# A change to a kernel

A Trainium2 kernel in raw Bass. Each change is traced through the code before it is run; then its result is given, and at the end why.

## The inputs

From the reference program:

~~~python
D_MODEL = 1024
BATCH = 1
SEQ = 256
DEPTH = 1
POOL_WINDOWS = (2, 4, 8, 16)
POOL_WIDTH = D_MODEL // 2
POOL_GROUP = POOL_WIDTH // len(POOL_WINDOWS)
HEAD_DIM = 64
ATTN_GROUPS = ((128, 1), (512, 4), (2048, 16))
HEADS_PER_GROUP = 4
N_HEADS = HEADS_PER_GROUP * len(ATTN_GROUPS)
ATTN_WIDTH = N_HEADS * HEAD_DIM
ATTN_OUT_WIDTH = HEADS_PER_GROUP * HEAD_DIM
ATTN_BLOCK = 128
ROT_DIM = HEAD_DIM // 4
ROPE_THETA = 500000.0
N_BRANCHES = 2
IN_WIDTH = POOL_WIDTH + 3 * ATTN_WIDTH + N_BRANCHES * D_MODEL
N_EXPERTS = 32
TOP_K = 4
D_EXPERT = D_MODEL
SWIGLU_ALPHA = 1.702
SWIGLU_LIMIT = 7.0
MOE_BLOCK = 256
DN_ALPHA = (2.0 * DEPTH) ** 0.25
DN_BETA = (8.0 * DEPTH) ** -0.25
LN_EPS = 1e-5
NEG_INF = -1e30
kernel_name = "hybrid_pool_dilated_attn_moe_deepnorm_adaln"
_drawn_inputs = setup_inputs
def setup_inputs(seed: int = 0) -> dict:
    key = jax.random.key(seed)
    ks = jax.random.split(key, 26)
    nrm = lambda k, shape, s: jax.random.normal(k, shape, jnp.float32) * s
    Dd, L = D_MODEL, DEPTH
    G = len(POOL_WINDOWS)
    x = jax.random.normal(ks[0], (BATCH, SEQ, Dd), jnp.float32)
    c = jax.random.normal(ks[1], (BATCH, Dd), jnp.float32)
    offs = jax.random.randint(ks[2], (BATCH, 1), 0, 4096, jnp.int32)
    positions = (jnp.arange(SEQ, dtype=jnp.int32)[None, :] + offs).astype(jnp.int32)
    return {
        "x": x,
        "c": c,
        "positions": positions,
        "w_ada": nrm(ks[3], (L, Dd, 6 * Dd), 0.1 * Dd ** -0.5),
        "b_ada": nrm(ks[4], (L, 6 * Dd), 0.01),
        "w_in": nrm(ks[5], (L, Dd, IN_WIDTH), Dd ** -0.5),
        "pool_w": nrm(ks[6], (L, G, POOL_GROUP, POOL_GROUP), POOL_GROUP ** -0.5),
        "pool_scale": 1.0 + nrm(ks[7], (L, POOL_WIDTH), 0.1),
        "w_pool_out": nrm(ks[8], (L, POOL_WIDTH, Dd), POOL_WIDTH ** -0.5),
        "w_attn_out": nrm(ks[9], (L, ATTN_OUT_WIDTH, Dd), ATTN_OUT_WIDTH ** -0.5),
        "w_o": nrm(ks[10], (L, Dd, Dd), DN_BETA * Dd ** -0.5),
        "ln1_g": 1.0 + nrm(ks[11], (L, Dd), 0.02),
        "ln1_b": nrm(ks[12], (L, Dd), 0.02),
        "w_router": nrm(ks[13], (L, Dd, N_EXPERTS), Dd ** -0.5),
        "b_router": nrm(ks[14], (L, N_EXPERTS), 0.01),
        "w_gate": nrm(ks[15], (L, N_EXPERTS, Dd, D_EXPERT), Dd ** -0.5),
        "b_gate": nrm(ks[16], (L, N_EXPERTS, D_EXPERT), 0.01),
        "w_up": nrm(ks[17], (L, N_EXPERTS, Dd, D_EXPERT), Dd ** -0.5),
        "b_up": nrm(ks[18], (L, N_EXPERTS, D_EXPERT), 0.01),
        "w_down": nrm(ks[19], (L, N_EXPERTS, D_EXPERT, Dd), DN_BETA * D_EXPERT ** -0.5),
        "b_down": nrm(ks[20], (L, N_EXPERTS, Dd), 0.01),
        "ln2_g": 1.0 + nrm(ks[21], (L, Dd), 0.02),
        "ln2_b": nrm(ks[22], (L, Dd), 0.02),
    }
def setup_inputs(seed=0):
    import zlib
    import numpy as np
    out = dict(_drawn_inputs(seed))
    spreads = {}
    factors = {'b_router': 3.385,
     'b_gate': 22.614,
     'b_up': 33.017,
     'b_down': 8.0,
     'ln2_g': 7.593,
     'ln2_b': 7.795}
    for name, (base, spread) in spreads.items():
        noise = np.random.default_rng([zlib.crc32(name.encode()), seed]).standard_normal(out[name].shape)
        drawn = base * np.exp(spread * noise) if base else spread * noise
        out[name] = __import__('jax').numpy.asarray(drawn.astype(out[name].dtype))
    for name, factor in factors.items():
        out[name] = (out[name] * factor).astype(out[name].dtype)
    return out
~~~

## The kernel

This version passes the check below. Parts that the changes do not touch are left out, as marked.

~~~python
import math
from contextlib import ExitStack
import numpy as np
import concourse.bass as bass
from concourse import mybir
F32 = mybir.dt.float32
BF16 = mybir.dt.bfloat16
I32 = mybir.dt.int32
U32 = mybir.dt.uint32
ALU = mybir.AluOpType
ACT = mybir.ActivationFunctionType
AX = mybir.AxisListType
P = 128
D = 1024
S = 256
NT = S // P
KT = D // P
HALF = 512
POOL_WIDTH = D // 2
POOL_WINDOWS = (2, 4, 8, 16)
PG = len(POOL_WINDOWS)
HEAD_DIM = 64
GROUPS = ((128, 1), (512, 4), (2048, 16))
NG = len(GROUPS)
HEAD_SLOTS = 4
ATTN_WIDTH = NG * HEAD_SLOTS * HEAD_DIM
QT = ATTN_WIDTH // P
ROT_DIM = HEAD_DIM // 4
ROPE_THETA = 500000.0
NE = 32
TOP_K = 4
CAP = 64
CHUNKS = S // CAP - 1
SWIGLU_ALPHA = 1.702
SWIGLU_LIMIT = 7.0
DN_ALPHA = 2.0 ** 0.25
LN_EPS = 1e-5
NEG_INF = -1e30
SLOT = 4096
SLOTS = 8
FRONT_SLOTS = 6
EXTRA = 2
UNITS = 6
BODY = 4
TURNS = NE // BODY
DVE_KT = 6
FRONT = [("ada", 0), ("ada", 1), ("ada", 2), ("ada", 3), ("in", 1), ("in", 2), ("in", 3), ("ada", 4),
# ... lines 48 to 50 left out
IN_COLS = [(0, 512), (512, 1024), (1024, 1536), (1536, 2048), (2048, 2560), (2560, 2816)] + \
          [(2816 + 512 * j, 3328 + 512 * j) for j in range(4)]
SLOT_OF = {u: n % FRONT_SLOTS for n, u in enumerate(FRONT)}
TURN_OF = {u: n // FRONT_SLOTS + 1 for n, u in enumerate(FRONT)}
FILLS = [sum(n % FRONT_SLOTS == s for n in range(len(FRONT))) if s < FRONT_SLOTS else 0 for s in range(SLOTS)]
RING = [6, 7, 2, 3, 4, 5, 0, 1]
C_IDENT, C_PERM, C_TRI = 0, 128, 256
C_RANKS, C_EXPERTS, C_PICK, C_RCNT = 384, 448, 480, 512
C_FREQ, C_EPS, C_DROP1, C_DROP2, C_ONE = 576, 577, 578, 579, 580
N_CONST = 581
PADDED = NE + 2
TWO_PI_PARTS = []
# ... lines 63 to 67 left out
ROUND = 1.5 * 2.0 ** 23
# ... lines 69 to 99 left out
def layer_kernel(nc, x, c, positions, w_ada, b_ada, w_in, pool_w, pool_scale, w_pool_out, w_attn_out, w_o,
# ... lines 101 to 103 left out
    with ctx:
        def sb(name, shape, dt=F32):
            return ctx.enter_context(nc.sbuf_tensor(name, shape, dt))
        def sem(name):
            return ctx.enter_context(nc.semaphore(name))
# ... lines 109 to 122 left out
        def view(t, start, size, dt=F32, parts=P):
            a = t[0:parts, start:start + size]
            return a if dt is F32 else a.bitcast(dt)
# ... lines 126 to 166 left out
        top_n, top_s, top_r = (view(attn_region, 120 + 2 * k, 2) for k in range(3))
        terms = view(attn_region, 128, NT * TOP_K * NE).rearrange("p (t k e) -> p t k e", t=NT, k=TOP_K)
        weight = view(attn_region, 384, NT * PADDED).rearrange("p (t e) -> p t e", t=NT)
        rank1 = view(attn_region, 452, NT * PADDED).rearrange("p (t e) -> p t e", t=NT)
        chosen = view(attn_region, 520, 32, BF16).rearrange("p (t e) -> p t e", t=NT)
        b_router_sb = router_w[0:1, KT, :]
        tri_bf = view(attn_region, 584, 64, BF16)
        chosen_f = terms[:, :, 0, :]
        u2_parts = view(gate_region, 0, 3072, BF16).rearrange("p (m t n) -> p m t n", m=3, t=NT)
        y = view(gate_region, 3072, HALF)
        gate_min = view(gate_region, 3584, HALF)
        x_sel = view(feat_region, 0, 1024).rearrange("p (b k r) -> p b k r", b=2, k=KT)
        h = view(feat_region, 1024, HALF)
        h_t = view(feat_region, 1536, HALF).rearrange("p (c n) -> p c n", c=4)
        sig = view(acc_region, 0, HALF)
        up_c = view(acc_region, 512, HALF)
        scatter_t = view(ln_tok, 0, 512).rearrange("p (b t n) -> p b t n", b=2, t=NT)
        scatter = view(row_region, 0, NT * P).rearrange("p (t c r) -> p t c r", t=NT, c=2)
        pick_tok = view(row_region, 384, 128, BF16).rearrange("p (b t r) -> p b t r", b=2, t=NT)
        gate2_halves = view(row_region, 512, HALF)
        pick_bias = view(attn_region, 0, 64, BF16, parts=96).rearrange("p (b r) -> p b r", b=2)
        late_rank = view(attn_region, 648, 2).rearrange("p (t r) -> p t r", t=NT)
        scaled_ident = view(acc_region, 0, P)
        y_late = x_tok[:, 0, 0:HALF]
        ident = const[:, C_IDENT:C_IDENT + P]
        ranks = const[:, C_RANKS:C_RANKS + CAP]
        one = const[:, C_ONE:C_ONE + 1]
        eps = const[:, C_EPS:C_EPS + 1]
        bank = [ctx.enter_context(nc.psum_tensor(f"bank{b}", [P, HALF], F32)) for b in range(8)]
        T_BANKS = (4, 0, 1)
        G_BANK, U_BANK, Y_BANK, M_BANK = bank[4], bank[5], bank[6], bank[7]
        def slot(s):
            return ring[:, s * SLOT:(s + 1) * SLOT]
        def unit_view(u):
            s = slot(SLOT_OF[u])
            if u[0] in ("ada", "in"):
                n = HALF if u[0] == "ada" else IN_COLS[u[1]][1] - IN_COLS[u[1]][0]
                return s[:, 0:KT * n].rearrange("p (k n) -> p k n", k=KT)
            k = 2 if u[0] == "attn_out" else 4
            return s[:, 0:k * D].rearrange("p (k n) -> p k n", k=k)
        def unit_source(u):
            kind, j = u
            if kind == "ada":
                w = w_ada[0][:, HALF * j:HALF * (j + 1)]
            elif kind == "in":
                w = w_in[0][:, IN_COLS[j][0]:IN_COLS[j][1]]
            elif kind == "o":
                w = w_o[0][HALF * j:HALF * (j + 1), :]
            else:
                w = (w_attn_out if kind == "attn_out" else w_pool_out)[0]
            return w.rearrange("(k p) n -> p k n", p=P)
        expert_rows = [w[0].rearrange("e k n -> (e k) n") for w in (w_gate, w_up, w_down)]
        def expert_view(m):
            return slot(RING[m % SLOTS]).rearrange("p (k n) -> p k n", k=4)
# ... lines 221 to 223 left out
        def expert_source(expert, k):
            rows = expert_rows[k // 2][bass.ds(expert * D + HALF * (k % 2), HALF), :]
            return rows.rearrange("(p k) n -> p k n", k=4)
        def feature_cols(k):
            return slice(HALF * (k // 4) + k % 4, HALF * (k // 4 + 1), 4)
        ld_x, ld_c, ld_const, ld_masks = [sem("ld_x0"), sem("ld_x1")], sem("ld_c"), sem("ld_const"), sem("ld_masks")
# ... lines 230 to 232 left out
        pe_unit_used = sem("pe_unit_used")
# ... lines 234 to 295 left out
        misc_read = sem("misc_read")
# ... lines 297 to 299 left out
        h_ready = sem("h_ready")
        h_t_done = sem("h_t_done")
# ... lines 302 to 309 left out
        ovf_pe, ovf_act, ovf_dve = sem("ovf_pe"), sem("ovf_act"), sem("ovf_dve")
# ... lines 311 to 314 left out
        JOB_GATES = len(jobs)
        jobs += [(("in", 6 + n // 2), n % 2) for n in range(8)]
        JOB_POOL = len(jobs)
        def job_bank(n):
            return bank[6 + n % 2]
        def landed(eng, u):
            eng.wait_ge(slot_landed[SLOT_OF[u]], 16 * TURN_OF[u])
        block = ctx.enter_context(nc.Block())
        @block.sync
        def _(sp):
# ... lines 325 to 330 left out
            def wait_used(u):
                if u[0] == "ada" and u[1] < 4:
                    sp.wait_ge(acc_read, u[1] + 1)
                elif u[0] == "ada":
                    sp.wait_ge(acc_ready, u[1] + 1)
                elif u[0] == "in":
                    sp.wait_ge(job_done, max(n for n, (v, _) in enumerate(jobs) if v == u) + 1)
                elif u[0] == "o":
                    sp.wait_ge(mix_done, 2 * NT)
                else:
                    sp.wait_ge(branch_done, KT // 2)
# ... lines 342 to 353 left out
            def source(m):
                return expert_source(m // UNITS, m % UNITS)
# ... lines 356 to 363 left out
            for m in range(SLOTS + EXTRA, BODY * UNITS):
                before = m - EXTRA - SLOTS
                if before == SLOTS:
                    sp.wait_ge(pe_unit_used, SLOTS + 1)
                    for r, w in enumerate((ln2_g, ln2_b)):
                        sp.dma_start(ln_rows[:, r, :], w.to_broadcast([P, D])).then_inc(ld_ln2, 16)
                sp.wait_ge(pe_unit_used, before + 1 if before < SLOTS else before + EXTRA + 1)
                sp.dma_start(expert_view(m - EXTRA), source(m)) \
                  .then_inc(slot_landed[RING[(m - EXTRA) % SLOTS]], 16)
            with sp.Fori(1, TURNS) as i:
                for n in range(BODY * UNITS):
                    sp.wait_ge(pe_unit_used, i * (BODY * UNITS) + (n - SLOTS + 1))
                    sp.dma_start(expert_view(n - EXTRA), expert_source(i * BODY + n // UNITS, n % UNITS)) \
                      .then_inc(slot_landed[RING[(n - EXTRA) % SLOTS]], 16)
# ... lines 378 to 391 left out
        def _(act):
            act.dma_start(c_col, c[0].rearrange("(k p) -> p k", p=P), allow_slow_non_contiguous=True).then_inc(ld_c, 16)
            act.dma_start(const[:, :], const_table).then_inc(ld_const, 16)
            act.wait_ge(ld_c, 16)
            nc.scalar.activation(c_sig, c_col, ACT.Sigmoid).then_inc(sig_c_ready, 1)
            act.wait_ge(ld_const, 16)
            nc.scalar.activation(one_bf, one.to_broadcast([P, 2]), ACT.Copy)
            nc.scalar.activation(pick_rows, const[:, C_PICK:C_PICK + NE], ACT.Copy).then_inc(pick_ready, 1)
            for t in range(NT):
                act.wait_ge(moments_ready, t + 1)
# ... lines 402 to 408 left out
            act.dma_start(pool_scale_c, pool_scale[0].rearrange("(g d) -> d g", g=PG),
                          allow_slow_non_contiguous=True).then_inc(ld_pool, 16)
            act.dma_start(router_w[:, 0:KT, :], w_router[0].rearrange("(k p) e -> p k e", p=P)) \
               .then_inc(ld_router, 16)
# ... lines 413 to 418 left out
            def row(j, src=bank[5]):
                act.wait_ge(acc_read, j + 1)
                r = j - 4
                nc.scalar.activation(ada_rows[:, r // 2, (r % 2) * HALF:(r % 2 + 1) * HALF], src[:, :],
                                     ACT.Copy, bias=0.0 if r // 2 == 1 else 1.0).then_inc(row_ready, 1)
            def job(n):
                act.wait_ge(job_done, n + 1)
                src = job_bank(n)[:, :]
                pair = src.rearrange("p (j t) -> p j t", j=2)
                if n < 6:
                    nc.scalar.activation(qk[:, 2 * n:2 * n + 2, :], pair, ACT.Copy).then_inc(job_read, 1)
                elif n < 8:
                    nc.scalar.activation(v_tok[:, n - 6, 0:HALF], src, ACT.Copy).then_inc(job_read, 1)
                elif n == 8:
                    nc.scalar.activation(v_tok[:, :, HALF:ATTN_WIDTH], pair, ACT.Copy).then_inc(job_read, 1)
                elif n < JOB_GATES:
                    j = 2 * (n - 9)
                    nc.scalar.activation(xp_t[:, j:j + 2, :], pair, ACT.Copy).then_inc(job_read, 1)
                elif n < JOB_POOL:
                    j = 2 * (n - JOB_GATES)
# ... lines 439 to 491 left out
            def norm_std(t, k):
                act.wait_ge(moments_ready, 2 + 2 * t + k + 1)
                nc.scalar.activation(std[:, t:t + 1], moments[:, t, 1:2], ACT.Sqrt, bias=eps).then_inc(std_ready, 1)
            def u2_t_half(t, b):
                act.wait_ge(u2_t_done, 2 * t + b + 1)
                nc.scalar.activation(u_t[:, 4 * b:4 * b + 4, t * P:(t + 1) * P],
                                     bank[6 + b][:, :].rearrange("p (k t) -> p k t", k=4),
                                     ACT.Copy).then_inc(u2_t_ready, 1)
            def part(t, m):
                if (t, m) == (1, 1):
                    act.wait_ge(rest_dve_ready, 1)
                elif m > 0:
                    act.wait_ge(rest_ready, (1, 2, 0, 3)[2 * t + m - 1])
                nc.scalar.activation(u2_parts[:, m, t, :], u2[:, t, :], ACT.Copy).then_inc(part_ready, 1)
            def top_exp(t):
                act.wait_ge(top_ready, t + 1)
                nc.scalar.activation(top_e[:, t, :], top_v[:, t, 0:TOP_K], ACT.Exp, bias=top_n[:, t:t + 1],
                                     accum_out=top_s[:, t:t + 1]).then_inc(top_exp_ready, 1)
# ... lines 510 to 517 left out
            row(11, bank[3])
            nc.scalar.activation(scaled_ident, ident, ACT.Copy, scale=DN_ALPHA).then_inc(scaled_ready, 1)
            act.wait_ge(row_ready, 8)
            for hf in range(2):
# ... lines 522 to 524 left out
            norm_std(1, 1)
            nc.scalar.activation(tri_bf, const[:, C_TRI:C_TRI + P], ACT.Copy).then_inc(tri_ready, 1)
            nc.scalar.activation(small[:, 102:103], eps, ACT.Exp)
            part(0, 1)
# ... lines 529 to 539 left out
            for hf in range(2):
                rows = slice(hf * CAP, hf * CAP + NE)
                last = nc.scalar.activation(scatter_t[rows, 1],
                                            U_BANK[rows, 0:S].rearrange("p (t n) -> p t n", t=NT), ACT.Copy)
            last.then_inc(weight_t_ready, 1)
            act.wait_ge(gather_done, 1)
            nc.scalar.activation(x_sel[:, 0], M_BANK[:, :].rearrange("p (k r) -> p k r", k=KT), ACT.Copy) \
              .then_inc(misc_read, 1)
            with act.Fori(0, TURNS) as i:
                for j in range(BODY):
                    act.wait_ge(gather_done, i * BODY + (j + 2))
                    nc.scalar.activation(x_sel[:, (j + 1) % 2], M_BANK[:, :].rearrange("p (k r) -> p k r", k=KT),
                                         ACT.Copy).then_inc(misc_read, 1)
                    act.wait_ge(scatter_t_done, i * BODY + (j + 1))
                    nc.scalar.activation(scatter_t[:, j % 2], M_BANK[:, 0:S].rearrange("p (t n) -> p t n", t=NT),
                                         ACT.Copy).then_inc(misc_read, 1)
                    act.wait_ge(gate_min_ready, i * BODY + (j + 1))
                    nc.scalar.activation(sig, gate_min, ACT.Sigmoid, scale=SWIGLU_ALPHA).then_inc(sig_ready, 1)
                    act.wait_ge(h_t_done, i * BODY + (j + 1))
                    nc.scalar.activation(h_t, M_BANK[:, :].rearrange("p (c n) -> p c n", c=4), ACT.Copy) \
                      .then_inc(misc_read, 1)
            act.wait_ge(most_ready, 1)
            most = act.value_load(most_i[0:1, :], min_val=0, max_val=S)
            with act.If(most > CAP):
                with act.Fori(0, NE) as e:
                    for n in range(CHUNKS):
                        act.wait_ge(ovf_pe, e * (6 * CHUNKS) + (6 * n + 2))
                        nc.scalar.activation(x_sel[:, 0], M_BANK[:, :].rearrange("p (k r) -> p k r", k=KT),
                                             ACT.Copy).then_inc(ovf_act, 1)
                        act.wait_ge(ovf_pe, e * (6 * CHUNKS) + (6 * n + 3))
                        nc.scalar.activation(scatter_t[:, 0], M_BANK[:, 0:S].rearrange("p (t n) -> p t n", t=NT),
                                             ACT.Copy).then_inc(ovf_act, 1)
                        act.wait_ge(ovf_dve, e * (4 * CHUNKS) + (4 * n + 2))
                        nc.scalar.activation(sig, gate_min, ACT.Sigmoid, scale=SWIGLU_ALPHA).then_inc(ovf_act, 1)
                        act.wait_ge(ovf_pe, e * (6 * CHUNKS) + (6 * n + 5))
                        nc.scalar.activation(h_t, M_BANK[:, :].rearrange("p (c n) -> p c n", c=4), ACT.Copy) \
                          .then_inc(ovf_act, 1)
            for t in range(NT):
                act.wait_ge(final_moments, t + 1)
                nc.scalar.activation(std[:, t:t + 1], moments[:, t, 1:2], ACT.Sqrt, bias=eps).then_inc(final_std, 1)
        @block.vector
        def _(dve):
            counts = {}
            def step(ins, s=dve_chain):
                counts[s.name] = counts.get(s.name, 0) + 1
                ins.then_inc(s, 1)
                dve.wait_ge(s, counts[s.name])
            def split(raw, parts):
                step(nc.vector.tensor_copy(parts, raw))
                for drop in (C_DROP1, C_DROP2):
                    step(nc.vector.scalar_tensor_tensor(out=raw, in0=parts, scalar=const[0:96, drop:drop + 1],
                                                        in1=raw, op0=ALU.mult, op1=ALU.add))
                    step(nc.vector.tensor_copy(parts, raw), parts_ready if drop == C_DROP2 else dve_chain)
            dve.wait_ge(sig_c_ready, 1)
            step(nc.vector.tensor_tensor(c_silu, c_col, c_sig, ALU.mult), silu_ready)
            def norm(src, dst, t, n_std):
                for hf in range(2):
                    step(nc.vector.bn_stats(stats[:, t, hf, :], src[:, t, hf * HALF:(hf + 1) * HALF]))
                step(nc.vector.bn_aggr(moments[:, t, :], stats[:, t]), moments_ready)
                dve.wait_ge(std_ready, n_std)
                step(nc.vector.reciprocal(rstd[:, t:t + 1], std[:, t:t + 1]))
                return nc.vector.tensor_scalar(dst[:, t, :], src[:, t, :], moments[:, t, 0:1], rstd[:, t:t + 1],
                                               ALU.subtract, ALU.mult)
            def scaled_norm(src, dst, t, n_std, scale_row, shift_row, s=dve_chain):
                step(nc.vector.bn_aggr(moments[:, t, :], stats[:, t]), moments_ready)
                step(nc.vector.scalar_tensor_tensor(out=dst[:, t, :], in0=src[:, t, :], scalar=moments[:, t, 0:1],
# ... lines 606 to 656 left out
            def rotate(n):
                dve.wait_ge(trig_ready, 2)
                dve.wait_ge(partner_done, n + 1)
                pair, part = qk[:, 2 * n:2 * n + 2, :], bank[2 + n % 2][:, :].rearrange("p (j t) -> p j t", j=2)
                cos2, sin2 = (a.unsqueeze(1).to_broadcast([P, 2, S]) for a in (cos, sin))
                step(nc.vector.tensor_tensor(rot_tmp, part, sin2, ALU.mult))
                step(nc.vector.tensor_tensor(pair, pair, cos2, ALU.mult))
                step(nc.vector.tensor_tensor(pair, pair, rot_tmp, ALU.add), rotated)
# ... lines 665 to 754 left out
            step(nc.vector.scalar_tensor_tensor(out=rank1[:, :, 0:NE],
                                                in0=Y_BANK[:, 0:NT * NE].rearrange("p (t e) -> p t e", t=NT),
                                                scalar=1.0, in1=chosen_f, op0=ALU.add, op1=ALU.mult), moe_chain)
            def pick_expert(e, b):
                col = rank1[:, :, bass.ds(e, 1)].to_broadcast([P, NT, CAP])
                return nc.vector.tensor_tensor(pick_tok[:, b], ranks.unsqueeze(1).to_broadcast([P, NT, CAP]),
                                               col, ALU.is_equal)
            twice = [P, NT, 2, CAP]
            def scatter_hits(e):
                col = rank1[:, :, bass.ds(e, 1)].unsqueeze(3).to_broadcast(twice)
                return nc.vector.tensor_tensor(scatter, ranks.unsqueeze(1).unsqueeze(1).to_broadcast(twice), col,
                                               ALU.is_equal)
            def scatter_weights(e):
                col = weight[:, :, bass.ds(e, 1)].unsqueeze(3).to_broadcast(twice)
                return nc.vector.tensor_tensor(scatter, scatter, col, ALU.mult)
            def pick_biases(e, b):
                col = const[0:96, C_PICK:C_PICK + NE + 1][:, bass.ds(e, 1)].to_broadcast([96, CAP])
                return nc.vector.tensor_scalar(pick_bias[:, b, :], col, 1.0, None, ALU.mult)
            pick_biases(0, 0)
            pick_expert(0, 0).then_inc(picked, 1)
            pick_expert(1, 1).then_inc(picked, 1)
            step(scatter_hits(0), moe_chain)
            scatter_weights(0).then_inc(scatter_ready, 1)
            step(nc.vector.tensor_reduce(most_f, rank1[:, :, 0:NE], AX.XY, ALU.max), most_f_ready)
            dve.wait_ge(gate2_ready, 1)
            base = counts[moe_chain.name]
            own = 3
            with dve.Fori(0, TURNS) as i:
                for j in range(BODY):
                    def chain(ins, k):
                        ins.then_inc(moe_chain, 1)
                        dve.wait_ge(moe_chain, i * (BODY * own) + (base + j * own + k + 1))
                    dve.wait_ge(gate_done, i * BODY + (j + 1))
                    nc.vector.tensor_scalar(gate_min, G_BANK[:, :], SWIGLU_LIMIT, None, ALU.min) \
                      .then_inc(gate_min_ready, 1)
                    pick_biases(i * BODY + (j + 1), (j + 1) % 2)
                    pick_expert(i * BODY + (j + 2), j % 2).then_inc(picked, 1)
                    dve.wait_ge(scatter_t_done, i * BODY + (j + 1))
                    chain(scatter_hits(i * BODY + (j + 1)), 0)
                    scatter_weights(i * BODY + (j + 1)).then_inc(scatter_ready, 1)
                    dve.wait_ge(up_done, i * BODY + (j + 1))
                    chain(nc.vector.tensor_scalar(up_c, U_BANK[:, :], SWIGLU_LIMIT, -SWIGLU_LIMIT,
                                                  ALU.min, ALU.max), 1)
                    dve.wait_ge(gate_min_ready, i * BODY + (j + 1))
                    chain(nc.vector.scalar_tensor_tensor(out=up_c, in0=up_c, scalar=1.0, in1=gate_min,
                                                         op0=ALU.add, op1=ALU.mult), 2)
                    dve.wait_ge(sig_ready, i * BODY + (j + 1))
                    nc.vector.tensor_tensor(h, up_c, sig, ALU.mult).then_inc(h_ready, 1)
                    dve.wait_ge(pe_unit_used, i * (BODY * UNITS) + UNITS * (j + 1))
                    nc.vector.tensor_tensor(y, Y_BANK[:, :], gate2_halves, ALU.mult).then_inc(y_ready, 1)
            dve.wait_ge(most_ready, 1)
            most = dve.value_load(most_i[0:1, :], min_val=0, max_val=S)
            own_ovf = 6
            with dve.If(most > CAP):
                with dve.Fori(0, NE) as e:
                    for n in range(CHUNKS):
                        k = [0]
                        def chain(ins):
                            k[0] += 1
                            ins.then_inc(ovf_chain, 1)
                            dve.wait_ge(ovf_chain, e * (CHUNKS * own_ovf) + (n * own_ovf + k[0]))
                        chain(nc.vector.tensor_scalar(late_rank, rank1[:, :, bass.ds(e, 1)], -float(CAP * (n + 1)),
                                                      None, ALU.add))
                        chain(pick_biases(e, 0))
                        chain(nc.vector.tensor_tensor(pick_tok[:, 0], ranks.unsqueeze(1).to_broadcast([P, NT, CAP]),
                                                      late_rank.to_broadcast([P, NT, CAP]), ALU.is_equal))
                        chain(nc.vector.tensor_copy(scatter, pick_tok[:, 0].unsqueeze(2).to_broadcast(twice)))
                        scatter_weights(e).then_inc(ovf_dve, 1)
                        dve.wait_ge(ovf_pe, e * (6 * CHUNKS) + (6 * n + 4))
                        nc.vector.tensor_scalar(gate_min, G_BANK[:, :], SWIGLU_LIMIT, None, ALU.min) \
                          .then_inc(ovf_dve, 1)
                        chain(nc.vector.tensor_scalar(up_c, U_BANK[:, :], SWIGLU_LIMIT, -SWIGLU_LIMIT,
                                                      ALU.min, ALU.max))
                        dve.wait_ge(ovf_dve, e * (4 * CHUNKS) + (4 * n + 2))
                        chain(nc.vector.scalar_tensor_tensor(out=up_c, in0=up_c, scalar=1.0, in1=gate_min,
                                                             op0=ALU.add, op1=ALU.mult))
                        dve.wait_ge(ovf_act, e * (4 * CHUNKS) + (4 * n + 3))
                        nc.vector.tensor_tensor(h, up_c, sig, ALU.mult).then_inc(ovf_dve, 1)
                        dve.wait_ge(ovf_pe, e * (6 * CHUNKS) + (6 * n + 6))
                        nc.vector.tensor_tensor(y_late, Y_BANK[:, :], gate2_halves, ALU.mult).then_inc(ovf_dve, 1)
                        assert k[0] == own_ovf
            n_final = [0]
            def final(ins):
                n_final[0] += 1
                ins.then_inc(final_chain, 1)
                dve.wait_ge(final_chain, n_final[0])
            dve.wait_ge(ld_ln2, 32)
            for t in range(NT):
# ... lines 843 to 854 left out
                for hf in range(2):
                    cols = slice(hf * HALF, (hf + 1) * HALF)
                    nc.vector.scalar_tensor_tensor(out=x_tok[:, t, cols], in0=x_tok[:, t, cols],
                                                   scalar=rstd[:, t:t + 1], in1=ln_rows[:, 1, cols],
                                                   op0=ALU.mult, op1=ALU.add).then_inc(out_ready, 1)
        @block.gpsimd
        def _(pool):
            count = [0]
            def step(ins):
                count[0] += 1
                ins.then_inc(pool_chain, 1)
                pool.wait_ge(pool_chain, count[0])
            nc.gpsimd.memset(b_ada_raw, 0.0).then_inc(raw_cleared, 1)
            pool.wait_ge(job_read, JOB_GATES)
# ... lines 869 to 896 left out
            pool.wait_ge(most_f_ready, 1)
            nc.gpsimd.partition_all_reduce(most_all, most_f, P, bass.bass_isa.ReduceOp.max).then_inc(most_all_ready, 1)
            pool.wait_ge(most_all_ready, 1)
            nc.gpsimd.tensor_copy(most_i, most_all).then_inc(most_ready, 1)
        @block.tensor
        def _(pe):
# ... lines 903 to 910 left out
            for j in range(4):
# ... lines 912 to 927 left out
                last.then_inc(acc_read, 1)
            def row(j, dst=bank[5]):
                pe.wait_ge(acc_ready, j + 1)
                if 4 < j < 10:
                    pe.wait_ge(row_ready, j - 4)
                nc.tensor.matmul(dst[:, :], one.to_broadcast([P, P]), ada_acc[:, j % 2, :],
                                 start=True, stop=False)
                nc.tensor.matmul(dst[:, :], pick_rows[0:96, j:j + 1].to_broadcast([96, P]), ada_parts[:, :],
                                 start=False, stop=True).then_inc(acc_read, 1)
            def job(n):
                u, part = jobs[n]
# ... lines 939 to 957 left out
            def partner(n):
                pe.wait_ge(job_read, n + 1)
                if n >= 2:
                    pe.wait_ge(rotated, n - 1)
                nc.tensor.matmul(bank[2 + n % 2][:, :], const[:, C_PERM:C_PERM + P],
                                 qk[:, 2 * n:2 * n + 2, :].rearrange("p j t -> p (j t)"),
                                 start=True, stop=True).then_inc(partner_done, 1)
            job(0)
            for n in range(1, 7):
# ... lines 967 to 1048 left out
            for t in range(NT):
# ... lines 1050 to 1066 left out
                nc.tensor.matmul(bank[4 + t][:, 0:NE], one[0:1, :].to_broadcast([1, P]), b_router_sb,
                                 start=False, stop=True).then_inc(logits_done, 1)
                for n in ((0, 1, 2), (3,))[t]:
                    if n == 0:
# ... lines 1071 to 1074 left out
                    nc.tensor.matmul(bank[n][:, :], scaled_ident, x_tok[:, n // 2, (n % 2) * HALF:(n % 2 + 1) * HALF],
                                     start=True, stop=False).then_inc(seeded, 1)
            pe.wait_ge(weight_ready, 1)
            pe.wait_ge(tri_ready, 1)
            nc.tensor.matmul(Y_BANK[:, 0:NE], tri_bf, chosen[:, 0, :], start=True, stop=True)
            nc.tensor.matmul(Y_BANK[:, NE:2 * NE], one_bf[:, 0:1].to_broadcast([P, P]), chosen[:, 0, :],
                             start=True, stop=False)
            nc.tensor.matmul(Y_BANK[:, NE:2 * NE], tri_bf, chosen[:, 1, :], start=False, stop=True) \
              .then_inc(rank_done, 1)
            for t in range(NT):
                for hf in range(2):
                    last = nc.tensor.matmul(U_BANK[hf * CAP:hf * CAP + NE, t * P:(t + 1) * P],
                                            weight[:, t, 0:NE], ident, start=True, stop=True)
            last.then_inc(weight_t_done, 1)
            def gather(b):
                for k in range(KT):
                    for t in range(NT):
                        for m in range(3):
                            last = nc.tensor.matmul(M_BANK[:, k * CAP:(k + 1) * CAP],
                                                    u2_parts[:, m, t, feature_cols(k)], pick_tok[:, b, t, :],
                                                    start=(t, m) == (0, 0), stop=(t, m) == (NT - 1, 2))
                return last
            def transpose_scatter():
                for t in range(NT):
                    last = nc.tensor.transpose(M_BANK[:, t * P:(t + 1) * P],
                                               scatter[:, t].rearrange("p c r -> p (c r)"), ident)
                return last
            def stream(dst, lhs, tiles, k0, first, last_one):
                for k in range(4):
                    for hf in range(2):
                        last = nc.tensor.matmul(dst[hf * CAP:(hf + 1) * CAP, :], lhs(k0 + k),
                                                tiles[k][:, hf * HALF:(hf + 1) * HALF],
                                                start=first and k == 0, stop=last_one and k == 3)
                return last
            def add_bias(dst, b, which):
                for hf in range(2):
                    last = nc.tensor.matmul(dst[hf * CAP:(hf + 1) * CAP, :], pick_bias[:, b, :],
                                            bias_parts[:, which, hf * HALF:(hf + 1) * HALF],
                                            start=False, stop=True)
                return last
            def ring_tiles(m):
                return [expert_view(m)[:, k, :] for k in range(4)]
            def hidden_t(kt):
                return h_t[:, kt % 4, (kt // 4) * CAP:(kt // 4 + 1) * CAP]
            def transpose_hidden():
                for k in range(4):
                    last = nc.tensor.transpose(M_BANK[:, k * P:(k + 1) * P], h[:, feature_cols(k)], ident)
                return last
            def combine(t, b, values, stop, done=None):
                for hf in range(2):
                    rows = slice(hf * CAP, (hf + 1) * CAP)
                    last = nc.tensor.matmul(bank[2 * t + hf][:, :], scatter_t[rows, b, t, :], values[rows, :],
                                            start=False, stop=stop)
                    if done is not None:
                        last.then_inc(done, 1)
                return last
            pe.wait_ge(picked, 1)
            pe.wait_ge(part_ready, 3 * NT)
            gather(0).then_inc(gather_done, 1)
            def turn(i, first):
                for j in range(BODY):
                    n0 = UNITS * j
                    b = j % 2
                    def unit_landed(k):
                        n = n0 + k
                        if first and SLOTS <= n < SLOTS + EXTRA:
                            pe.wait_ge(extra_landed[n - SLOTS], 32)
                            return
                        m = n if first and n < SLOTS else n - EXTRA
                        s = RING[m % SLOTS]
                        pe.wait_ge(slot_landed[s], i * (16 * BODY * UNITS // SLOTS) + 16 * (FILLS[s] + m // SLOTS + 1))
                    def tiles(k):
                        n = n0 + k
                        if first and SLOTS <= n < SLOTS + EXTRA:
                            return extra_tiles[n - SLOTS]
                        return ring_tiles(n if first and n < SLOTS else n - EXTRA)
                    for k in range(2):
                        unit_landed(k)
                        if k == 0:
                            pe.wait_ge(misc_read, i * (3 * BODY) + (3 * j + 1))
                        stream(G_BANK, lambda kt: x_sel[:, b, kt, :], tiles(k), 4 * k, k == 0, False) \
                            .then_inc(pe_unit_used, 1)
                        if k == 0:
                            pe.wait_ge(picked, i * BODY + (j + 2))
                            gather(1 - b).then_inc(gather_done, 1)
                    add_bias(G_BANK, b, 0).then_inc(gate_done, 1)
                    pe.wait_ge(scatter_ready, i * BODY + (j + 1))
                    pe.wait_ge(misc_read, i * (3 * BODY) + (3 * j + 2))
                    transpose_scatter().then_inc(scatter_t_done, 1)
                    for k in range(2):
                        unit_landed(2 + k)
                        stream(U_BANK, lambda kt: x_sel[:, b, kt, :], tiles(2 + k), 4 * k, k == 0, False) \
                            .then_inc(pe_unit_used, 1)
                        if k == 0:
                            pe.wait_ge(y_ready, i * BODY + (j + 1))
                            combine(0, 1 - b, y, False)
                    add_bias(U_BANK, b, 1).then_inc(up_done, 1)
                    combine(1, 1 - b, y, False)
                    pe.wait_ge(h_ready, i * BODY + (j + 1))
                    pe.wait_ge(misc_read, i * (3 * BODY) + (3 * j + 3))
                    transpose_hidden().then_inc(h_t_done, 1)
                    pe.wait_ge(misc_read, i * (3 * BODY) + (3 * j + 4))
                    for k in range(2):
                        unit_landed(4 + k)
                        stream(Y_BANK, hidden_t, tiles(4 + k), 4 * k, k == 0, k == 1) \
                            .then_inc(pe_unit_used, 1)
            turn(0, True)
            with pe.Fori(1, TURNS) as i:
                turn(i, False)
            pe.wait_ge(most_ready, 1)
            most = pe.value_load(most_i[0:1, :], min_val=0, max_val=S)
            with pe.If(most > CAP):
                pe.wait_ge(y_ready, NE + 1)
                pe.sem_inc(ovf_pe, 1)
                with pe.Fori(0, NE) as e:
                    pe.wait_ge(ovf_landed, e * (16 * UNITS) + 16 * UNITS)
                    for n in range(CHUNKS):
                        def act_step(k):
                            pe.wait_ge(ovf_act, e * (4 * CHUNKS) + (4 * n + k))
                        def dve_step(k):
                            pe.wait_ge(ovf_dve, e * (4 * CHUNKS) + (4 * n + k))
# ... lines 1196 to 1200 left out
                        for k in range(2):
                            stream(G_BANK, lambda kt: x_sel[:, 0, kt, :], ring_tiles(k), 4 * k, k == 0, False)
                        add_bias(G_BANK, 0, 0)
                        for k in range(2):
                            stream(U_BANK, lambda kt: x_sel[:, 0, kt, :], ring_tiles(2 + k), 4 * k, k == 0, False)
                        add_bias(U_BANK, 0, 1).then_inc(ovf_pe, 1)
                        dve_step(3)
                        transpose_hidden().then_inc(ovf_pe, 1)
# ... lines 1209 to 1219 left out
INPUTS = ["x", "c", "positions", "w_ada", "b_ada", "w_in", "pool_w", "pool_scale", "w_pool_out", "w_attn_out",
          "w_o", "ln1_g", "ln1_b", "w_router", "b_router", "w_gate", "b_gate", "w_up", "b_up", "w_down", "b_down",
          "ln2_g", "ln2_b"]
def kernel(**inputs):
# ... lines 1224 to 1229 left out
    aps = [nc.dram_tensor(name, a.shape, mybir.dt.from_np(a.dtype), kind="ExternalInput").ap()
           for name, a in arrays.items()]
    out = nc.dram_tensor("out", (1, S, D), F32, kind="ExternalOutput").ap()
# ... lines 1233 to 1236 left out
~~~

## The check

Each version is built for the chip and then run in the instruction-level simulator with its race detector on. The run must end, and the outputs must be finite and agree with the reference within bounds. A version can fail by a data race, a semaphore race, a deadlock, NaN or inf, wrong values, a read of memory that it has not written, or a refusal by the build. The simulator fills memory that was never written with NaN and refuses most reads of bytes that still belong to an earlier tile.

## Change 1, to the kernel above

~~~diff
--- before.py
+++ after.py
@@ -179,6 +179,8 @@
         h = view(feat_region, 1024, HALF)
         h_t = view(feat_region, 1536, HALF).rearrange("p (c n) -> p c n", c=4)
         sig = view(acc_region, 0, HALF)
+        def pair_cols(t, c):
+            return t.rearrange("p (q k) -> p q k", k=4)[:, :, 2 * c:2 * c + 2]
         up_c = view(acc_region, 512, HALF)
         scatter_t = view(ln_tok, 0, 512).rearrange("p (b t n) -> p b t n", b=2, t=NT)
         scatter = view(row_region, 0, NT * P).rearrange("p (t c r) -> p t c r", t=NT, c=2)
@@ -555,9 +557,11 @@
                                          ACT.Copy).then_inc(misc_read, 1)
                     act.wait_ge(gate_min_ready, i * BODY + (j + 1))
                     nc.scalar.activation(sig, gate_min, ACT.Sigmoid, scale=SWIGLU_ALPHA).then_inc(sig_ready, 1)
-                    act.wait_ge(h_t_done, i * BODY + (j + 1))
-                    nc.scalar.activation(h_t, M_BANK[:, :].rearrange("p (c n) -> p c n", c=4), ACT.Copy) \
-                      .then_inc(misc_read, 1)
+                    for piece in range(2):
+                        act.wait_ge(h_t_done, i * (2 * BODY) + (2 * j + piece + 1))
+                        nc.scalar.activation(h_t[:, 2 * piece:2 * piece + 2],
+                                             M_BANK[:, piece * S:(piece + 1) * S].rearrange("p (c n) -> p c n", c=2),
+                                             ACT.Copy).then_inc(misc_read, 1)
             act.wait_ge(most_ready, 1)
             most = act.value_load(most_i[0:1, :], min_val=0, max_val=S)
             with act.If(most > CAP):
@@ -778,7 +782,7 @@
             step(nc.vector.tensor_reduce(most_f, rank1[:, :, 0:NE], AX.XY, ALU.max), most_f_ready)
             dve.wait_ge(gate2_ready, 1)
             base = counts[moe_chain.name]
-            own = 3
+            own = 5
             with dve.Fori(0, TURNS) as i:
                 for j in range(BODY):
                     def chain(ins, k):
@@ -793,13 +797,15 @@
                     chain(scatter_hits(i * BODY + (j + 1)), 0)
                     scatter_weights(i * BODY + (j + 1)).then_inc(scatter_ready, 1)
                     dve.wait_ge(up_done, i * BODY + (j + 1))
-                    chain(nc.vector.tensor_scalar(up_c, U_BANK[:, :], SWIGLU_LIMIT, -SWIGLU_LIMIT,
-                                                  ALU.min, ALU.max), 1)
                     dve.wait_ge(gate_min_ready, i * BODY + (j + 1))
-                    chain(nc.vector.scalar_tensor_tensor(out=up_c, in0=up_c, scalar=1.0, in1=gate_min,
-                                                         op0=ALU.add, op1=ALU.mult), 2)
                     dve.wait_ge(sig_ready, i * BODY + (j + 1))
-                    nc.vector.tensor_tensor(h, up_c, sig, ALU.mult).then_inc(h_ready, 1)
+                    for c in range(2):
+                        up, gm, sg, hc = (pair_cols(a, c) for a in (up_c, gate_min, sig, h))
+                        chain(nc.vector.tensor_scalar(up, pair_cols(U_BANK[:, :], c), SWIGLU_LIMIT, -SWIGLU_LIMIT,
+                                                      ALU.min, ALU.max), 1 + 2 * c)
+                        chain(nc.vector.scalar_tensor_tensor(out=up, in0=up, scalar=1.0, in1=gm,
+                                                             op0=ALU.add, op1=ALU.mult), 2 + 2 * c)
+                        nc.vector.tensor_tensor(hc, up, sg, ALU.mult).then_inc(h_ready, 1)
                     dve.wait_ge(pe_unit_used, i * (BODY * UNITS) + UNITS * (j + 1))
                     nc.vector.tensor_tensor(y, Y_BANK[:, :], gate2_halves, ALU.mult).then_inc(y_ready, 1)
             dve.wait_ge(most_ready, 1)
@@ -1099,12 +1105,12 @@
                     last = nc.tensor.transpose(M_BANK[:, t * P:(t + 1) * P],
                                                scatter[:, t].rearrange("p c r -> p (c r)"), ident)
                 return last
-            def stream(dst, lhs, tiles, k0, first, last_one):
-                for k in range(4):
+            def stream(dst, lhs, tiles, k0, first, last_one, start=0, count=4):
+                for k in range(start, start + count):
                     for hf in range(2):
                         last = nc.tensor.matmul(dst[hf * CAP:(hf + 1) * CAP, :], lhs(k0 + k),
                                                 tiles[k][:, hf * HALF:(hf + 1) * HALF],
-                                                start=first and k == 0, stop=last_one and k == 3)
+                                                start=first and k == start, stop=last_one and k == 3)
                 return last
             def add_bias(dst, b, which):
                 for hf in range(2):
@@ -1116,8 +1122,8 @@
                 return [expert_view(m)[:, k, :] for k in range(4)]
             def hidden_t(kt):
                 return h_t[:, kt % 4, (kt // 4) * CAP:(kt // 4 + 1) * CAP]
-            def transpose_hidden():
-                for k in range(4):
+            def transpose_hidden(start=0, count=4):
+                for k in range(start, start + count):
                     last = nc.tensor.transpose(M_BANK[:, k * P:(k + 1) * P], h[:, feature_cols(k)], ident)
                 return last
             def combine(t, b, values, stop, done=None):
@@ -1151,7 +1157,7 @@
                     for k in range(2):
                         unit_landed(k)
                         if k == 0:
-                            pe.wait_ge(misc_read, i * (3 * BODY) + (3 * j + 1))
+                            pe.wait_ge(misc_read, i * (4 * BODY) + (4 * j + 1))
                         stream(G_BANK, lambda kt: x_sel[:, b, kt, :], tiles(k), 4 * k, k == 0, False) \
                             .then_inc(pe_unit_used, 1)
                         if k == 0:
@@ -1159,7 +1165,7 @@
                             gather(1 - b).then_inc(gather_done, 1)
                     add_bias(G_BANK, b, 0).then_inc(gate_done, 1)
                     pe.wait_ge(scatter_ready, i * BODY + (j + 1))
-                    pe.wait_ge(misc_read, i * (3 * BODY) + (3 * j + 2))
+                    pe.wait_ge(misc_read, i * (4 * BODY) + (4 * j + 2))
                     transpose_scatter().then_inc(scatter_t_done, 1)
                     for k in range(2):
                         unit_landed(2 + k)
@@ -1170,14 +1176,17 @@
                             combine(0, 1 - b, y, False)
                     add_bias(U_BANK, b, 1).then_inc(up_done, 1)
                     combine(1, 1 - b, y, False)
-                    pe.wait_ge(h_ready, i * BODY + (j + 1))
-                    pe.wait_ge(misc_read, i * (3 * BODY) + (3 * j + 3))
-                    transpose_hidden().then_inc(h_t_done, 1)
-                    pe.wait_ge(misc_read, i * (3 * BODY) + (3 * j + 4))
-                    for k in range(2):
-                        unit_landed(4 + k)
-                        stream(Y_BANK, hidden_t, tiles(4 + k), 4 * k, k == 0, k == 1) \
-                            .then_inc(pe_unit_used, 1)
+                    pe.wait_ge(misc_read, i * (4 * BODY) + (4 * j + 3))
+                    for c in range(2):
+                        pe.wait_ge(h_ready, i * (2 * BODY) + (2 * j + c + 1))
+                        transpose_hidden(2 * c, 2).then_inc(h_t_done, 1)
+                    unit_landed(4)
+                    for c in range(2):
+                        pe.wait_ge(misc_read, i * (4 * BODY) + (4 * j + 4 + c))
+                        last = stream(Y_BANK, hidden_t, tiles(4), 0, c == 0, False, 2 * c, 2)
+                    last.then_inc(pe_unit_used, 1)
+                    unit_landed(5)
+                    stream(Y_BANK, hidden_t, tiles(5), 4, False, True).then_inc(pe_unit_used, 1)
             turn(0, True)
             with pe.Fori(1, TURNS) as i:
                 turn(i, False)
~~~

### Trace

1. Hunks in order.
- `pair_cols(t, c)`: a new view helper. A 512-column row becomes 128 groups of 4, of which columns 2c and 2c+1 are kept.
- ACT loop: one `h_t` copy becomes two. Piece 0 reads `M_BANK` columns 0:256, piece 1 reads 256:512. Waits on `h_t_done` and increments of `misc_read` rise.
- DVE: `own` goes from 3 to 5.
- DVE loop: clamp, gate product and `h` run once per column pair. The `sig_ready` wait moves ahead of the clamp, and `h_ready` rises by 2 per expert.
- PE helpers: `stream` and `transpose_hidden` take `start` and `count`.
- PE turn: `misc_read` waits use stride 4. Hidden transposes go in two parts, and the unit 4 stream is split.

2. Do the columns match? `feature_cols(k)` for k = 0..3 is `slice(k, 512, 4)`. For c = 0, `pair_cols` writes residues 0 and 1 of `h`, and `transpose_hidden(0, 2)` reads k = 0, 1. For c = 1, residues 2 and 3 meet k = 2, 3. The DVE write of the second pair shares no byte with the PE read of the first.

3. Is every new operand legal? `up_c`, `gate_min`, `sig` and `h` become [128, 128, 2] views with step 4 along one partition. The `U_BANK` operand is the only PSUM input of its clamp and is fp32. Four bytes per element keeps the starts aligned, and no new memory is taken.

4. `moe_chain` counts: per expert `chain` gets k = 0 (`scatter_hits`), then 1, 2 for c = 0 and 3, 4 for c = 1. That is five increments, equal to `own = 5`. At i = 0, j = 0 the waits are base+1..base+5; j = 1 starts at base+6; i = 1, j = 0 starts at base+21. At i = 7, j = 3 the last wait is base+160, which the 160 loop increments meet.

5. `misc_read` counts: one increment precedes the loop, then each expert gives x_sel, scatter_t, piece 0 and piece 1.
- j = 0: the start waits 1, `transpose_scatter` waits 2, the hidden transposes wait 3, the Y stream waits 4 and 5.
- j = 1: the start waits 5, which is piece 1 of j = 0, so `gather` cannot overwrite an unread `M_BANK`.
- i = 4, j = 2: the start waits 64+9 = 73 = 1 + 4·18.
- i = 7, j = 3: the last wait is 112+12+5 = 129, the total.
All increments come from ACT in order.

6. `h_ready` and `h_t_done`: two per expert. At j = 0 PE waits 1 and 2, and ACT waits 1 and 2. At i = 7, j = 3 the values are 56+6+1 = 63 and 64. One producer engine raises each. No shown line outside the turn waits on either name.

7. Could the moved `sig_ready` wait deadlock? DVE raises `gate_min_ready` early in the turn. ACT reaches `sig` after `gather_done` and `scatter_t_done`, both raised by PE before `up_done`. PE waits for `h_ready` only after its U work. `scatter_ready` is raised by DVE before the moved wait. No cycle forms.

8. Y accumulation: for c = 0, `start=first and k == start` opens the group at k = 0 for both halves, which lie in different quadrants. For c = 1, `first` is False, so no bits are cleared. Unit 5 runs k0 = 4 with `first` False and stops at k = 3. `hidden_t(0)` and `hidden_t(1)` read what piece 0 wrote; `hidden_t(2)` and `(3)` come after the wait for 4j+5. `pe_unit_used` still rises six times, so the ring waits in the sync engine keep their meaning.

9. Reuse of `up_c`, `sig` and `h`: before the next expert DVE waits `pe_unit_used` at 6(j+1), and PE gets there only after both `h_ready` increments. ACT rewrites `sig` only after `h_t_done` of part 1, itself after both products. These are ordered.

10. Is `M_BANK` shared safely between ACT and PE inside the two pieces? PE runs:
`pe.wait_ge(misc_read, i * (4 * BODY) + (4 * j + 3))`
then for c = 0 waits `h_ready` 2j+1, transposes into columns 0:256 and raises `h_t_done`. ACT may now read `M_BANK[:, 0:S]` on all 128 partitions. For c = 1 PE waits only for `h_ready` 2j+2, then transposes k = 2, 3 into columns 256:512 of the same `bank[7]`.

11. Could something else order that ACT read before the second transposes? At j = 0 the read would have to raise `misc_read` to 4 first. The wait for 4 stands after both transposes, in the Y loop. `h_ready` 2 comes from DVE, whose second pair waits only on `moe_chain`; DVE waits on nothing that piece 0 produces. The chain from ACT's read to PE's write is therefore empty in either direction.

12. Do disjoint columns save it? The Trainium skill's PSUM page says that a TensorE write and a ScalarE read in one bank and quadrant at the same time raise `PSUM_COLLISION`, even at disjoint columns, and that the guard must be by bank. Here all four quadrants are common. The three DVE operations of the second pair tend to delay the transposes past ACT's 256-column copy, so the overlap in time is only possible; nothing orders it, though. The removed form raised `h_t_done` once after all four transposes, so reader and writer of the bank never met.

13. Other banks: `U_BANK` is read by DVE while PE writes `M_BANK`, `bank[2]` and `bank[3]`, and U is written again only for the next expert, after both `h_ready`. The overflow branch calls both helpers with defaults, which reproduce the old loops. The lines after the overflow streams are left out and carry no weight here.

14. Weighing: counts, column maps and accumulation flags close, so wrong values and a hang are unlikely. The one fault is ACT's piece 0 read of `M_BANK` beside PE's transposes of k = 2, 3 in the same bank, unordered for every expert. The forecast is a PSUM bank conflict reported as a data race, with the reservation that the detector might judge only bytes or actual overlap in time.

Verdict before the run: it fails with a data race (chance of passing: 33 in 100).

### Result

The version failed with a data race.

~~~text
PsumBankConflict: PSUM bank conflict (core 0): PE WRITE(bank7) and the earlier Activation READ(bank7) both use PSUM bank 7, partitions 0-31, and nothing orders them: the earlier instruction is Activation instruction #113 and engine PE is only synchronized with Activation instructions through #112.
Prior Instruction I-588 : ACT Activation wait:S[h_t_done]>=R[Activation_tmp_585] out=[dt.float32@feat_region_set+1536:[[2048, 128], [1, 256]]] in=[dt.float32@bank7_set:[[512, 128], [1, 256]], 0, 1, 0] func=ActivationFunctionType.Copy  update:S[misc_read]++1
Current Instruction I-2706 :  PE Matmult wait:S[h_ready]>=2 out=[dt.float32@bank7_set+256:[[512, 128], [1, 128]]] in=[dt.float32@const_set:[[581, 128], [1, 128]], dt.float32@feat_region_set+1026:[[2048, 128], [4, 128]]] start_tensor_calc=True stop_tensor_calc=True is_transpose=True tile_size=(128, 128) tile_position=(0, 0) 
~~~

## Trying a fix

Steps 10 to 12 found it: I-588 is ACT's piece 0 read of bank7, and I-2706 is PE's k = 2 transpose into column 256, released by h_ready 2 alone. PE must see misc_read 4j+4 first, because bank order needs ACT's completion.

~~~diff
--- before.py
+++ after.py
@@ -1177,6 +1177,6 @@
                     add_bias(U_BANK, b, 1).then_inc(up_done, 1)
                     combine(1, 1 - b, y, False)
-                    pe.wait_ge(misc_read, i * (4 * BODY) + (4 * j + 3))
                     for c in range(2):
+                        pe.wait_ge(misc_read, i * (4 * BODY) + (4 * j + 3 + c))
                         pe.wait_ge(h_ready, i * (2 * BODY) + (2 * j + c + 1))
                         transpose_hidden(2 * c, 2).then_inc(h_t_done, 1)
~~~

For c = 0 PE still waits for 4j+3; for c = 1 it waits for 4j+4, which ACT raises on completing piece 0. ACT needs only the earlier `h_t_done` 2j+1, so no cycle forms, and no count changes. Piece 1 is read before PE touches bank7 again, through 4j+5. The remaining risk is a hidden race between the strided views of `h`; PE reads and DVE writes there use disjoint columns, so passing is likely. Chance of passing: 89 in 100.

The patched version passed the check.

The run confirms that the `misc_read` wait at 4j+4 before part 1 clears the report, and no hidden race on `h` showed; the patched version was not run on a chip. The patch cures the fault. It gives up the overlap of piece 0's copy with part 1's transposes, and the same wait at c = 0 of the Y loop is now redundant. "PE must see misc_read 4j+4 first" holds only while both parts use `M_BANK` and piece 0 is read before part 1 is written.

## Why change 1 failed

The rule, from the Trainium skill's PSUM page, goes by bank and quadrant: a TensorE write and a ScalarE read there need an order between them, whatever columns they touch. Before the change one `h_t_done` followed all four transposes, so the copy could not run beside a transpose of the same expert.

A chip would be harmed if the two overlap in time: the PSUM page measures `PSUM_COLLISION` and wrong read data for that pairing (not run here).

The trace in hindsight. The forecast was right, by the real cause: steps 10, 11 and 12 hold and decide the case. Recounted: `moe_chain` 160, `misc_read` 73 at i = 4, j = 2 and 129 at the end, `h_ready` 63 and 64 all hold, and the patched version leaves these counts as they were. The result settles step 14's reservation: the detector judges by bank and quadrant, not by bytes, since the pair it names has disjoint columns, and by order, since its message says that nothing orders them. Step 13 set aside left-out overflow lines, which the finding does not need.

To carry over. When a PSUM producer and its reader are split into pieces, check that every write of one engine and every read of the other in the same bank and quadrant are ordered, in either direction, even where the columns are disjoint.
